# A change to a kernel

A Trainium2 kernel in raw Bass. Each change is traced through the code before it is run; then its result is given, and at the end why.

## The inputs

From the reference program:

~~~python
D_MODEL = 1024
BATCH = 1
SEQ = 256
DEPTH = 1
DEC_BATCH = 8
DEC_SEQ = 1
PAST_LEN = 2048
PAGE_SIZE = 128
HEAD_DIM = 64
ATTN_WIDTH = D_MODEL // 2
ATTN_HEADS = ATTN_WIDTH // HEAD_DIM
IDX_HEADS = 8
IDX_DIM = 64
TOPK_MAX = 256
Q_BLOCK = 128
POOL_WIDTH = D_MODEL - ATTN_WIDTH
POOL_WINDOWS = (2, 4, 8, 16)
POOL_GROUPS = len(POOL_WINDOWS)
POOL_CG = POOL_WIDTH // POOL_GROUPS
POOL_MAX = max(POOL_WINDOWS)
MIX_WIDTH = ATTN_WIDTH + POOL_WIDTH
IN_SPLITS = (ATTN_WIDTH, HEAD_DIM, HEAD_DIM, POOL_WIDTH, IDX_HEADS * IDX_DIM, IDX_DIM, IDX_HEADS)
IN_WIDTH = sum(IN_SPLITS)
N_MEM = 256
MEM_HEADS = 4
MEM_HEAD_DIM = D_MODEL // 8
N_EXPERTS = 32
TOP_K = 4
D_FF = D_MODEL
SWIGLU_LIMIT = 7.0
SWIGLU_ALPHA = 1.702
ROPE_THETA = 10000.0
EPS = 1e-6
NEG = -1e30
kernel_name = 'hymba_dsa_pool_moe_decode_step'
~~~

The reference program's inputs, by name, type and shape:

~~~text
x_prompt: float32 [1, 256, 1024]
x_sample: float32 [8, 1, 1024]
mem_prompt: float32 [1, 256, 1024]
cache_k: float32 [1, 160, 128, 64]
cache_v: float32 [1, 160, 128, 64]
cache_idx_k: float32 [1, 160, 128, 64]
state_pool: float32 [1, 8, 15, 512]
cache_mem_k: float32 [1, 8, 256, 4, 128]
cache_mem_v: float32 [1, 8, 256, 4, 128]
page_table: int32 [8, 16]
norm_mix: float32 [1, 1024]
w_in: float32 [1, 1024, 1736]
pool_w: float32 [1, 4, 128, 128]
pool_scale: float32 [1, 512]
w_o: float32 [1, 1024, 1024]
norm_mem: float32 [1, 1024]
w_mq: float32 [1, 1024, 4, 128]
w_mk: float32 [1, 1024, 4, 128]
w_mv: float32 [1, 1024, 4, 128]
w_mo: float32 [1, 4, 128, 1024]
norm_ffn: float32 [1, 1024]
router_w: float32 [1, 1024, 32]
router_b: float32 [1, 32]
w_up: float32 [1, 32, 1024, 2048]
b_up: float32 [1, 32, 2048]
w_down: float32 [1, 32, 1024, 1024]
b_down: float32 [1, 32, 1024]
norm_final: float32 [1024]
~~~

## The kernel

This version passes the check below. Parts that the changes do not touch are left out, as marked.

~~~python
from contextlib import ExitStack
import numpy as np
import concourse.bass as bass
from concourse import mybir
ALU = mybir.AluOpType
ACT = mybir.ActivationFunctionType
F32 = mybir.dt.float32
BF16 = mybir.dt.bfloat16
I32 = mybir.dt.int32
AX = mybir.AxisListType
P = 128
D = 1024
KD = D // P
TP = 256
# ... lines 15 to 17 left out
HD = 64
# ... lines 19 to 33 left out
NE = 32
# ... lines 35 to 43 left out
UNIT = 2048
BODY = 30
PARTS = 6
RING = 10
def shape_constants():
    c = {}
    p = np.arange(P)
    half = HD // 2
    inv = (10000.0 ** (-np.arange(half) / half)).astype(np.float32)
# ... lines 53 to 55 left out
    c["ident"] = np.eye(P)
    c["swap"] = np.eye(P)[p ^ half]
    c["cos"] = cos.T[p % half]
    c["sin"] = sin.T[p % half] * np.where(p % HD < half, -1.0, 1.0)[:, None]
# ... lines 60 to 113 left out
GROUPS = {
    "first": ["ident", "swap", "cos", "sin", "invcnt", "state_window", "block16", "steps", "head_of_row",
# ... lines 116 to 167 left out
def build(nc, ins, outs, consts, ybuf):
    (x_prompt, x_sample, mem_prompt, cache_k, cache_v, cache_idx_k, state_pool, cache_mem_k, cache_mem_v,
     page_table, norm_mix, w_in, pool_w, pool_scale, w_o, norm_mem, w_mq, w_mk, w_mv, w_mo, norm_ffn,
     router_w, router_b, w_up, b_up, w_down, b_down, norm_final) = ins
    (y_prompt, y_sample, new_k_p, new_v_p, new_idx_k_p, new_pool_p, new_mem_k_p, new_mem_v_p,
     new_k_s, new_v_s, new_idx_k_s, new_pool_s) = outs
    with ExitStack() as ctx:
        sems = {}
        def S(name):
            if name not in sems:
                sems[name] = ctx.enter_context(nc.semaphore(name))
            return sems[name]
# ... lines 180 to 215 left out
        ident = const("ident")
# ... lines 217 to 226 left out
        UT = misc(4, 16 + NT)
# ... lines 228 to 316 left out
        gate_b = at(temp_off, 512)
        sig_b = at(temp_off + 512, 512)
        act_b = stn
        actT = at(QB_off, 4, P)
# ... lines 321 to 352 left out
        def weights(use):
            return at(2 * (use % RING) * UNIT, 2 * UNIT)
# ... lines 355 to 358 left out
        outb_l = at(7 * UNIT, 512)
        psum = ctx.enter_context(nc.psum_tensor("psum", [P, 8 * 512], F32))
        banks = [psum[:, b * 512:(b + 1) * 512] for b in range(8)]
# ... lines 362 to 366 left out
        def take(pe, *job):
# ... lines 368 to 370 left out
            return banks[bank_of(n)]
# ... lines 372 to 375 left out
        def result(eng, *job):
            n = number[job]
            eng.wait_ge(S(f"filled{bank_of(n)}"), n // 8 + 1)
            return banks[bank_of(n)]
# ... lines 380 to 386 left out
        def by_sample(v, cols):
            return v[:, 0:288].rearrange("p (s x) -> p s x", s=2)[:, :, 0:128].rearrange(
                "p s (b j) -> p s b j", j=32)[:, :, :, cols]
        def spread_queries(eng, places):
            for src, off, col in ((qiT, home(12) + 3456, 8), (qT, QB_off, 0)):
                for o, lo in places:
                    eng.tensor_copy(by_sample(at(off, 288), slice(col + o, col + 8, 2))[lo:lo + 64],
                                    src[64 * o:64 * o + 64, :, TP:NT].rearrange("p h (s b) -> p s b h", s=2)
# ... lines 395 to 400 left out
        def store_keys(pool):
# ... lines 402 to 407 left out
            for t in range(2):
                rows = slice(t * P, (t + 1) * P)
# ... lines 410 to 431 left out
        def _(sp):
            def load(dst, src, name):
                sp.dma_start(dst, src).then_inc(S(name), 16)
# ... lines 435 to 452 left out
            for e in range(TS):
                sp.dma_start(ptab_v[e:P:TS, :], page_table.rearrange("b g -> g b"),
# ... lines 455 to 464 left out
            for o in range(2):
                wait_filled(sp, "sl", 3, o)
            load(w_mk_lo, w_mk_rows[:, 0:4, :], "w_mk_lo_in")
            load(w_mk_hi, w_mk_rows[:, 4:8, :], "w_mk_hi_in")
            for m in range(5, 9):
                wait_filled(sp, "z", m)
            load(w_mv_sb, w_mv[0].rearrange("(k p) h e -> p k (h e)", p=P), "w_mv_in")
            w_o_rows = w_o[0].rearrange("(k p) n -> p k n", p=P)
            wait_filled(sp, "mk", 1)
            load(w_o_sb[:, 6:8, :], w_o_rows[:, 6:8, :], "w_o_in")
            wait_filled(sp, "pw", 3)
            load(ybias[32:64, :], b_up[0, :, 0:D], "expert_bias_in")
            load(ybias[64:96, :], b_up[0, :, D:2 * D], "expert_bias_in")
            wait_filled(sp, "pv", 1)
            load(w_o_sb[:, 0:6, :], w_o_rows[:, 0:6, :], "w_o_in")
            wait_filled(sp, "spv")
            load(w_mq_sb, w_mq[0].rearrange("(k p) h e -> p k (h e)", p=P), "w_mq_in")
            load(at(group_at["late"], width["late"]), consts["late"], "late_tables_in")
            wait_filled(sp, "spo")
            load(km_raw, cache_mem_k[0].rearrange("b (t p) h e -> p b t (h e)", p=P), "km_in")
            load(w_mo_sb, w_mo[0].rearrange("h e n -> e h n"), "w_mo_in")
            wait_filled(sp, "wo", 7)
            load(vm, cache_mem_v[0].rearrange("b (t p) h e -> p b t (h e)", p=P), "vm_in")
            def load_half(use, e, half, name):
                o = use % PARTS - 4
                src = w_down[0, bass.ds(e, 1), o * 512:(o + 1) * 512, :].rearrange("o (p c) n -> p (o c) n", c=4)
                dst = weights(use).rearrange("p (c n) -> p c n", c=4)
                sp.dma_start(dst[:, 2 * half:2 * half + 2, :], src[:, 2 * half:2 * half + 2, :]).then_inc(S(name), 16)
# ... lines 493 to 499 stand in the diff
                else:
                    o = part - 4
                    src = w_down[0, bass.ds(e, 1), o * 512:(o + 1) * 512, :].rearrange("o (p c) n -> p (o c) n", c=4)
                    sp.dma_start(dst.rearrange("p (c n) -> p c n", c=4), src).then_inc(S(name), 16)
            def part_read(n, part):
                if part == 3:
                    sp.wait_ge(S("up_full"), n + 1)
                elif part == 5:
                    sp.wait_ge(S("down_full"), n + 1)
                else:
                    sp.wait_ge(S("part_read"), n * 4 + (part + 1 if part < 3 else 4))
            wait_filled(sp, "ckT", 15)
            for use in range(2):
                load_part(use, 0)
            wait_filled(sp, "sml")
            for use in range(2, 4):
                load_part(use, 0)
            wait_filled(sp, "smv", 1)
            for use in range(4, 6):
                load_part(use, 0)
            wait_filled(sp, "mpv", 3)
            sp.wait_ge(S("stored_small"), 16 * 11)
            load_part(6, 1)
            wait_filled(sp, "omt", 1)
            load_part(7, 1)
            wait_filled(sp, "mo", 7)
            load_part(8, 1)
            wait_filled(sp, "ss", 3)
            load_part(9, 1)
            sp.wait_ge(S("list_ready"), 3)
            loops = sp.value_load(n_loops[0:1, :], min_val=1, max_val=2)
            with sp.Fori(0, loops) as j:
                for use in range(BODY * PARTS):
                    n, later = use // PARTS, use + RING
                    if use == 0 or later % PARTS == 0:
                        e = sp.value_load(item_e[0:1, bass.ds(j * BODY + later // PARTS, 1)], min_val=0, max_val=NE - 1)
                    if use == 0:
                        sp.wait_ge(S("row_read"), j + 1)
                        load_half(later, e, 0, "slot0_in")
                        part_read(j * BODY, 0)
                        load_half(later, e, 1, "slot0_in")
                        continue
                    part_read(j * BODY + n, use % PARTS)
                    load_part(later, e)
            e = sp.value_load(item_e[0:1, bass.ds(loops * BODY + 1, 1)], min_val=0, max_val=NE - 1)
            sp.wait_ge(S("row_read"), loops + 1)
            load_half(RING, e, 0, "slot0_in")
            part_read(loops * BODY, 0)
            load_half(RING, e, 1, "slot0_in")
            part_read(loops * BODY, 1)
            load_half(RING + 1, e, 0, "slot1_in")
            load_half(RING + 1, e, 1, "last_half_in")
            part_read(loops * BODY, 2)
            load(gain_fin, norm_final.rearrange("(o d) -> o d", o=1).to_broadcast([P, D]), "gain_fin_in")
            for r in range(3):
                sp.wait_ge(S("y_ready"), r + 1)
                dst = y_prompt[0, r * P:(r + 1) * P, :] if r < 2 else y_sample.rearrange("b s d -> (b s) d")
                sp.dma_start(dst, ysb[0:ROWS[r], r, :]).then_inc(S("stored_y"), 16)
            sp.wait_ge(S("stored_y"), 48)
            sp.wait_ge(S("stored_state"), 16)
        @block.gpsimd
        def _(pool):
# ... lines 562 to 566 left out
            def gather(dst, cache, col, name):
                rows = cache[0].rearrange("n (q t) d -> (n q) (t d)", q=4)
                pool.indirect_dma_start(dst, None, rows, bass.IndirectOffsetOnAxis(ap=pidx[:, col:col + 1], axis=0)
# ... lines 570 to 573 left out
            def gather_values(n):
                rows = cache_v[0].rearrange("n (e t) d -> (n e) (t d)", e=8)
                pool.indirect_dma_start(V[:, n, :], None, rows, bass.IndirectOffsetOnAxis(ap=pidx_v[:, n:n + 1], axis=0)
# ... lines 577 to 593 left out
            for half in range(2):
                wait_filled(pool, "kt", 23 + 8 * half)
                for n in range(4 - 4 * half, 8 - 4 * half):
# ... lines 597 to 605 left out
            for g in range(4):
# ... lines 607 to 609 left out
                src = UT[:, g, 0:16 + TP]
                for n in range(g + 1):
                    d = 1 << n
                    lo = 2 * d - 1
                    dst = pool_a if n % 2 == 0 else pool_b
                    linked(pool.tensor_tensor(dst[:, lo:], src[:, lo:], src[:, lo - d:16 + TP - d], ALU.add))
                    src = dst
                pool.tensor_scalar(pooled[:, g, 16:TP], src[:, 32:16 + TP], 1.0 / POOL_W[g], None, ALU.mult)
                linked(pool.tensor_tensor(pooled[:, g, 0:16], src[:, 16:32], const("invcnt", 16)[:, g, :], ALU.mult))
# ... lines 619 to 638 left out
        def _(pe):
# ... lines 640 to 642 left out
            for n in range(9):
                pe.matmul(banks[bank_of(number["xT", KD - 1])][:, 0:P], ones, ones, start=True, stop=True)
            pe.wait_ge(S("ident_in"), 16)
            for t in range(3):
                pe.wait_ge(S(f"x_in{t}"), 16)
                r = ROWS[t]
                for k in range(KD):
                    b = banks[bank_of(number["xT", k])]
                    ins = pe.transpose(b[:, t * P:t * P + r], x_nat[0:r, t, k * P:(k + 1) * P], ident[0:r, 0:r])
                    if t == 2:
                        done(ins, "xT", k)
                if t == 0:
                    pe.wait_ge(S("gains_in"), 64)
                    b = banks[bank_of(number["xT", 0])]
                    pe.transpose(b[:, 384:412], gn[0:28, :], ident[0:28, 0:28])
# ... lines 658 to 714 left out
            def turn_keys(i):
                q = i // 8
                half = i // 4 % 2
                if i % 4 == 0:
                    pe.wait_ge(S(f"raw_{'ki'[half]}{q % 2}"), 16 * (q // 2 + 1))
                b = take(pe, "kt", i)
                for j in range(4):
                    pair = 4 * (i % 4) + j
                    ins = pe.transpose(b[:, j * P:(j + 1) * P],
                                       raw[q % 2][:, half, 2 * pair:2 * pair + 2, :].rearrange("p t d -> p (t d)"), ident)
                done(ins, "kt", i)
            def sample_logits(c):
# ... lines 727 to 729 left out
                for half, qq in enumerate((QB, QBI)):
                    for s in range(2):
                        for b4 in range(4):
                            n = 4 * s + b4
                            keys = KT[c % 2][:, half, n * NPG:(n + 1) * NPG, :].rearrange("p g t -> p (g t)")
                            for o in range(2):
                                rows = slice(64 * o, 64 * o + 64)
                                ins = pe.matmul(bs[o][32 * b4:32 * b4 + 32, 0:256], qq[rows, n, :],
                                                keys[rows, :], start=(half == s == 0), stop=(half == s == 1),
                                                skip_group_check=True)
                                if half == s == 1 and b4 == 3:
# ... lines 741 to 758 left out
            for t in range(3):
                ins = pe.transpose(b[0:ROWS[t], t * 72:(t + 1) * 72], kiT[0:72, t * P:t * P + ROWS[t]],
                                   ident[0:72, 0:72])
# ... lines 762 to 781 left out
            for t in range(3):
                ins = pe.transpose(b[0:ROWS[t], t * P:(t + 1) * P], kvT[:, t * P:t * P + ROWS[t]], ident)
# ... lines 784 to 814 left out
            def turn_memory(k):
                b = take(pe, "memT", k)
                pe.wait_ge(S("mem_in"), 16)
                for j in range(2):
                    for t in range(2):
                        ins = pe.transpose(b[:, j * 256 + t * P:j * 256 + (t + 1) * P],
                                           mem_nat[:, t, (k + j) * P:(k + j + 1) * P], ident)
# ... lines 822 to 838 left out
            def turn_probs(t, kt, g):
                b = take(pe, "pT", t, kt, g)
                pe.wait_ge(S("prob_p_ready"), t + 1)
                for i in range(4):
                    ins = pe.transpose(b[:, i * P:(i + 1) * P], prob[t][:, 4 * g + i, kt * P:(kt + 1) * P], ident)
                done(ins, "pT", t, kt, g)
            def memory_product(tag, t, w, lo=0, hi=KD):
                b = take(pe, tag, t) if lo == 0 else banks[bank_of(number[tag, t])]
# ... lines 847 to 862 left out
            for g in range(4):
                ins = pe.transpose(b[0:23, g * P:(g + 1) * P], UT[:, g, 16 + 241:16 + 264], ident)
# ... lines 865 to 906 left out
            for g in range(4):
                b = take(pe, "spT", g)
                pe.wait_ge(S("exp_s"), g + 1)
                for i in range(4):
                    ins = pe.transpose(b[:, i * P:(i + 1) * P], LGj[:, 4 * g + i], ident)
# ... lines 912 to 914 left out
            done(pe.transpose(b[0:1, 0:P], LG[:, PAST:NKEY], ident), "spn")
# ... lines 916 to 936 left out
            for g in range(2):
                b = take(pe, "mkT", g)
                for i in range(2):
                    for t in range(2):
                        h = 2 * g + i
                        ins = pe.transpose(b[:, i * NM + t * P:i * NM + (t + 1) * P],
                                           mknat[:, t, h * P:(h + 1) * P], ident)
# ... lines 944 to 946 left out
            for s in range(2):
                ins = pe.transpose(b[0:HD, s * P:(s + 1) * P], spo[:, s, :], ident)
# ... lines 949 to 961 left out
            def turn_cached(i):
                b = take(pe, "ckT", i)
                n = i // 2
                for j in range(2):
                    h = 2 * (i % 2) + j
                    for t in range(2):
                        ins = pe.transpose(b[:, j * NM + t * P:j * NM + (t + 1) * P],
                                           km_raw[:, n, t, h * P:(h + 1) * P], ident)
# ... lines 970 to 1009 left out
            for t in range(2):
                for m in range(2):
                    b = take(pe, "mpT", t, m)
                    pe.wait_ge(S("mprob_ready"), t + 3)
                    for h in range(MH):
                        ins = pe.transpose(b[:, h * P:(h + 1) * P], mprob[:, t, h * NM + m * P:h * NM + (m + 1) * P],
                                           ident)
# ... lines 1017 to 1019 left out
            for m in range(2):
                ins = pe.transpose(b[:, m * P:(m + 1) * P], smp[:, m * P:(m + 1) * P], ident)
# ... lines 1022 to 1044 left out
            for s in range(2):
                b = take(pe, "omt", s)
                wait_drained(pe, "smv", s)
                for h in range(MH):
                    ins = pe.transpose(b[:, h * P:(h + 1) * P], os_[:, s, h * P:(h + 1) * P], ident)
# ... lines 1050 to 1091 left out
            for g in range(2):
                pe.wait_ge(S("xn_ready"), 2 * KD + 4 * g + 4)
                for r in range(3):
                    b = take(pe, "xr", r, g)
                    for i in range(4):
                        k = 4 * g + i
                        ins = pe.transpose(b[0:ROWS[r], i * P:(i + 1) * P], h_gain[k][:, r * P:r * P + ROWS[r]], ident)
                    done(ins, "xr", r, g)
            psx, psx_t, psa_t, psh0, psh1, pso, psy0, psy1 = banks
            pss_t = psa_t
            held = bank_of(number[("pos",)])
            assert held in (5, 6, 7)
            gate_bank, item_bank = [banks[n] for n in (2, 5, 6, 7) if n != held][:2]
            def wait_last_drained(n):
                last = max(v for v in number.values() if bank_of(v) == n)
                pe.wait_ge(S(f"drained{n}"), last // 8 + 1)
# ... lines 1108 to 1113 left out
            def bias_rows():
                for o in range(2):
                    for g, ps in enumerate((psh0, psh1)):
                        rows = slice(32 + 32 * g, 64 + 32 * g)
                        pe.matmul(ps[64 * o:64 * o + 64, :], esel[rows, :], ybias[rows, o * 512:(o + 1) * 512],
                                  start=True, stop=False, skip_group_check=True)
            def gather_samples():
                for o in range(2):
                    ins = pe.matmul(psx[64 * o:64 * o + 64, :], slot_of[0:TS, 2, :],
                                    etab[0:TS, o * 512:(o + 1) * 512], start=False, stop=True, skip_group_check=True)
                ins.then_inc(S("xe_full"), 1)
            def turn_tokens(nth):
                pe.wait_ge(S("xe_copied"), nth)
                for c in range(4):
                    ins = pe.transpose(psx_t[:, c * P:(c + 1) * P], xe[:, c * P:(c + 1) * P], ident)
                ins.then_inc(S("xet_full"), 1)
            def turn_slots(src):
                for r in range(3):
# ... lines 1132 to 1140 stand in the diff
                for i, ps in enumerate(spread_banks):
                    c = 4 * half + i
                    ins = pe.matmul(ps[:, 0:NT], outb[:, c * P:(c + 1) * P], ST[:, :], start=True, stop=True)
                    if i % 2 == 1:
                        ins.then_inc(S("y_full"), 1)
            def part_here(j, use):
                first = use % RING == 0
                extra = 16 if first and use >= RING else 0
                pe.wait_ge(S(f"slot{use % RING}_in"), j * (16 * BODY * PARTS // RING + (16 if first else 0))
                           + 16 * (use // RING + 1) + extra)
            def up_rows(w, g, k):
                lhs = xeT[:, k % 4, 64 * (k // 4):64 * (k // 4) + 64]
                ps = (psh0, psh1)[g]
                for o in range(2):
                    ins = pe.matmul(ps[64 * o:64 * o + 64, :], lhs,
                                    w[:, k % 2, g * 1024 + o * 512:g * 1024 + (o + 1) * 512],
                                    start=False, stop=(k == 7), skip_group_check=True)
                return ins
            def finished_rows(n, pair, half):
                if half == 0:
                    pe.wait_ge(S("rows_out"), n + 1)
                    pe.wait_ge(S("rows_out2"), n + 1)
                else:
                    pe.wait_ge(S("y_added"), pair * 4 + 2)
                spread_rows(half)
            def up_product(j, i, n, pair, spreads):
                pe.wait_ge(S("xet_copied"), n + 1)
                for part in range(3):
                    use = i * PARTS + part
                    part_here(j, use)
                    w = weights(use).rearrange("p (c n) -> p c n", c=2)
                    for k in (2 * part, 2 * part + 1):
                        for g in range(2):
                            ins = up_rows(w, g, k)
                        if i == 0 and k == 0:
                            ins.then_inc(S("row_read"), 1)
                        if k % 2:
                            ins.then_inc(S("part_read"), 1)
                            if spreads and part < 2:
# ... lines 1180 to 1185 stand in the diff
                        ins = up_rows(w, g, k)
                    ins.then_inc(S(name), 1)
            def down_rows(w, k):
                lhs = actT[:, k % 4, 64 * (k // 4):64 * (k // 4) + 64]
                for o in range(2):
                    ins = pe.matmul(pso[64 * o:64 * o + 64, :], lhs, w[:, k % 4, o * 512:(o + 1) * 512],
                                    start=(k == 0), stop=(k == 7), skip_group_check=True)
                return ins
            def down_part(j, i, half, ks):
                use = i * PARTS + 4 + half
                if ks[0] % 4 == 0:
                    part_here(j, use)
                w = weights(use).rearrange("p (c n) -> p c n", c=4)
                for k in ks:
                    ins = down_rows(w, k)
                if ks[-1] % 4 == 3:
                    ins.then_inc(S(("part_read", "down_full")[half]), 1)
            def expert(j, i, n, pair, early=False):
# ... lines 1204 to 1206 left out
                gather_prompts(n + 2)
                pe.wait_ge(S("gate_ready"), n + 1)
                pe.wait_ge(S("up_clipped"), n + 1)
                bias_rows()
                gather_samples()
                pe.wait_ge(S("act_ready"), n + 1)
                pe.wait_ge(S("st_copied"), pair + 1)
                turn_activations()
                turn_tokens(n + 2)
                pe.wait_ge(S("actt_copied"), n + 1)
                down_part(j, i, 0, (0, 1, 2, 3))
                if i % 2 == 1:
                    pe.wait_ge(S("gated_ready"), n + 1)
                    turn_slots(gated)
                elif not early:
                    pe.wait_ge(S("xet_copied"), n + 2)
                    finished_rows(n, pair, 0)
                down_part(j, i, 1, (4, 5, 6, 7))
# ... lines 1225 to 1233 stand in the diff
                w, ps = ROWS[r], tiles[r][0]
                for o in range(2):
                    rows = slice(64 * o, 64 * o + 64)
                    pe.matmul(ps[0:w, o * 512:(o + 1) * 512], ST[rows, r * P:r * P + w], outb[rows, 0:512],
                              start=False, stop=False, skip_group_check=True)
            def last_expert(j, n, pair):
                pe.wait_ge(S("xet_copied"), n + 1)
                for part in range(4):
# ... lines 1242 to 1249 stand in the diff
                    ins.then_inc(S("part_read" if part < 3 else "up_full"), 1)
                    if part == 0:
                        pe.wait_ge(S("gated_ready"), n + 1)
                        turn_slots(gated)
                        pe.wait_ge(S("y_added"), pair * 4 + 4)
                        turn_residual(0)
                    elif part == 1:
                        turn_residual(1)
                        pe.wait_ge(S("st_copied"), pair + 2)
                        turn_slots(gated_l)
                pe.wait_ge(S("rows_out"), n + 1)
# ... lines 1261 to 1271 stand in the diff
            pe.wait_ge(S("expert_bias_in"), 32)
            pe.wait_ge(S("first_esel"), 1)
            wait_last_drained(3)
            wait_last_drained(4)
            bias_rows()
            b = take(pe, "pos")
            pe.wait_ge(S("masks_ready"), 1)
            pe.matmul(b[:, 0:96], const("before"), maskr.rearrange("p r e -> p (r e)"), start=True, stop=False,
                      skip_group_check=True)
            for r in range(3):
                pe.matmul(b[:, 96:128], ones, maskr[:, r, :], start=False, stop=(r == 2), skip_group_check=True)
            pe.matmul(b[:, 32:96].rearrange("p (a e) -> p a e", a=2), ones,
                      maskr[:, 0:1, :].to_broadcast([P, 2, NE]), start=False, stop=False, skip_group_check=True)
            done(pe.matmul(b[:, 64:96], ones, maskr[:, 1, :], start=False, stop=True, skip_group_check=True), "pos")
            for n in range(8):
                if n not in (3, 4, held):
                    wait_last_drained(n)
            gather_prompts(1)
            gather_samples()
            pe.wait_ge(S("list_ready"), 1)
            loops = pe.value_load(n_loops[0:1, :], min_val=1, max_val=2)
            pe.wait_ge(S("gates_ready"), 1)
            for r in range(3):
                ins = pe.transpose(gate_bank[0:NE, r * P:r * P + ROWS[r]], meta[0:ROWS[r], r, 1, :],
                                   ident[0:ROWS[r], 0:ROWS[r]])
            ins.then_inc(S("gates_turned"), 1)
            turn_tokens(1)
            pe.wait_ge(S("items_found"), 2)
            pe.matmul(item_bank[:, 0:LIST], ones, diag_e, start=True, stop=True)
            pe.matmul(item_bank[:, 128:128 + LIST], ones, diag[:, 0:LIST], start=True, stop=True
                      ).then_inc(S("items_spread"), 1)
            pe.wait_ge(S("down_bias_in"), 16)
            wait_drained(pe, "pos")
            with pe.Fori(0, loops) as j:
                for i in range(BODY):
                    expert(j, i, j * BODY + i, j * (BODY // 2) + i // 2)
# ... lines 1308 to 1313 stand in the diff
                if r == 2:
                    spread_before_last(2)
                for o in range(2):
                    ins = pe.matmul(ps[0:w, o * 512:(o + 1) * 512], ST_l[64 * o:64 * o + 64, r * P:r * P + w],
                                    outb_l[64 * o:64 * o + 64, :], start=False, stop=True, skip_group_check=True)
                ins.then_inc(S("y_sum"), 1)
        @block.scalar
        def _(act):
            def copy(out, in_, *job):
                ins = act.activation(out, in_, ACT.Copy)
                if job:
                    ins.then_inc(drained(*job), 1)
                return ins
            def squares(n, tag):
                act.activation(stat[:, 60:61], stat[:, 61:62], ACT.Sqrt)
                for m in range(KD):
                    wait_drained(act, tag, m)
                    act.activation(xnT[:, m, :], hT[:, m, :], ACT.Square).then_inc(S("squares"), 1)
                    if n == 3:
                        act.activation(h_gain[m], hT[:, m, :], ACT.Copy, scale=gains[:, 16 + m:17 + m]
# ... lines 1334 to 1349 left out
            for k in range(KD):
                b = result(act, "xT", k)
                act.activation(xnT[:, k, :], b[:, 0:NT], ACT.Copy, scale=gains[:, k:k + 1]).then_inc(S("xn_ready"), 1)
            def keep_z(m):
# ... lines 1354 to 1356 left out
                elif m == 4:
                    copy(kvT, b[:, 0:NT], "z", m)
                elif m in ROPED:
# ... lines 1360 to 1441 left out
            def scale_probs(t):
                act.wait_ge(S("sums_inverted"), t + 1)
                for h in range(NH):
                    ins = act.activation(prob[t][:, h, :], prob[t][:, h, :], ACT.Copy,
# ... lines 1446 to 1466 left out
            for g in range(4):
                b = result(act, "pw", g)
                act.activation(mixT[:, 4 + g, :], b[:, 0:NT], ACT.Copy, scale=gains[:, 24 + g:25 + g]
# ... lines 1470 to 1491 left out
            act.activation(spo, b[:, 0:2 * HD].rearrange("p (s d) -> p s d", s=2), ACT.Copy, scale=stat[:, 2:3]
# ... lines 1493 to 1552 left out
            for r, g in ((2, 0), (0, 1), (0, 0), (2, 1), (1, 0), (1, 1)):
# ... lines 1554 to 1558 left out
                act.activation(out.rearrange("p (c q) -> p c q", c=4), b[0:w, :].rearrange("p (q c) -> p c q", c=4),
                               ACT.Copy, scale=rstd_t[0:w, r:r + 1]).then_inc(drained("xr", r, g), 1)
            def copy_tokens(nth):
                act.wait_ge(S("xe_full"), nth)
                act.activation(xe, banks[0][:, :], ACT.Copy).then_inc(S("xe_copied"), 1)
            def copy_turned(nth):
                act.wait_ge(S("xet_full"), nth)
                act.activation(xeT.rearrange("p c q -> p (c q)"), banks[1][:, :], ACT.Copy).then_inc(S("xet_copied"), 1)
            act.wait_ge(S("top_ready"), 1)
            for r in range(3):
                w = ROWS[r]
                act.activation(expr[0:w, r, :], lgr[0:w, r, :], ACT.Exp, bias=stat[0:w, r:r + 1]).then_inc(S("exp_r"), 1)
            copy_tokens(1)
            copy_turned(1)
            act.wait_ge(S("gates_turned"), 1)
            act.wait_ge(S("zeroed"), 7)
            gate_bank = [banks[n] for n in (2, 5, 6, 7) if n != bank_of(number[("pos",)])][0]
            act.activation(ST[0:NE, :], gate_bank[0:NE, 0:NT], ACT.Copy).then_inc(S("st_copied"), 1)
            act.wait_ge(S("list_ready"), 3)
            loops = act.value_load(n_loops[0:1, :], min_val=1, max_val=2)
            def turn_out(dst, n):
                act.wait_ge(S("st_full"), n + 1)
                act.activation(dst, banks[2][:, 0:NT], ACT.Copy).then_inc(S("st_copied"), 1)
            def expert(b, n, pair, last, own_rows=True):
                if last:
                    turn_out(ST, pair)
                    turn_out(ST_l, pair + 1)
                act.wait_ge(S("gate_ready"), n + 1)
# ... lines 1587 to 1594 stand in the diff
                    turn_out(ST, pair)
                if own_rows:
                    act.wait_ge(S("down_full"), n + 1)
                    if b == 0:
                        act.wait_ge(S("y_full"), pair * 4 + 4)
                    act.activation(outb[64 * b:64 * b + 64, 512:1024], banks[5][64:128, :], ACT.Copy
                                   ).then_inc(S("rows_out2"), 1)
            with act.Fori(0, loops) as j:
                for i in range(BODY):
                    expert(i % 2, j * BODY + i, j * (BODY // 2) + i // 2, False)
# ... lines 1605 to 1610 stand in the diff
                act.wait_ge(S("y_sum"), r + 1)
                act.activation(ysb[0:w, r, :], psum[0:w, lo * 512:lo * 512 + D], ACT.Square,
                               accum_out=stat[0:w, 48 + r:49 + r]).then_inc(S("ysq"), 1)
                act.wait_ge(S("ysq"), r + 1)
                act.activation(stat[0:w, 54 + r:55 + r], stat[0:w, 48 + r:49 + r], ACT.Sqrt, bias=stat[0:w, 61:62],
                               scale=1.0 / D).then_inc(S("ystd"), 1)
        @block.vector
        def _(dve):
            steps = [0]
            def step():
                steps[0] += 1
                return 1
            def link(ins):
                steps[0] += 1
                ins.then_inc(S("dve_step"), 1)
                dve.wait_ge(S("dve_step"), steps[0])
            def scale_tokens(gain, factor):
                for k in range(KD):
                    ins = dve.scalar_tensor_tensor(out=xnT[:, k, :], in0=hT[:, k, :], scalar=gains[:, gain + k:gain + k + 1],
# ... lines 1630 to 1662 left out
            for r in range(3):
                dve.tensor_scalar(xdiag[:, r, :], ident, stat[:, 56 + r:57 + r], None, ALU.mult
# ... lines 1665 to 1677 left out
            def rotate(m):
# ... lines 1679 to 1685 left out
                if m in (4, 13):
                    own, rest = (kvT, slice(64, P)) if m == 4 else (kiT, slice(64, 72))
# ... lines 1688 to 1743 left out
            for t in range(2):
# ... lines 1745 to 1747 left out
                for n in range(TOPK_P // 8):
                    src = a if n == 0 else x
                    link(dve.max(top8, src))
                    if n < TOPK_P // 8 - 1:
                        link(dve.match_replace(x, top8, src, -FMAX))
# ... lines 1753 to 1790 left out
            def beside_round(r):
                if r in (0, 1):
                    take_logits(1, r)
                elif r == 2:
                    max_logits(1, 0, 4)
                    invert_sums(0)
                elif r == 3:
                    max_logits(1, 1, 4).then_inc(S("max_p"), 1)
                elif r == 5:
                    invert_sums(1)
                elif r == 6:
# ... lines 1802 to 1812 left out
            need, below, upper, part, offset, row_cnt = (small[:, n:n + 1] for n in (8, 9, 10, 11, 12, 13))
# ... lines 1814 to 1820 left out
            dve.tensor_scalar(part, b[:, 0:1], -8.5, sign, ALU.add, ALU.mult).then_inc(drained("cnt", 0), 1)
# ... lines 1822 to 1825 left out
            link(dve.tensor_scalar(bits, part, -0.5, float(1 << ROUNDS[0]), ALU.add, ALU.mult))
# ... lines 1827 to 1844 left out
            dve.tensor_scalar(part, below, 2.0, -1.0, ALU.mult, ALU.add).then_inc(S("dve_step"), step())
            link(dve.tensor_scalar(need, below, -float(NKEY), float(TOPK_S), ALU.mult, ALU.add))
            b = result(dve, "ge")
            dve.tensor_scalar(offset, b[:, 0:1], part, need, ALU.mult, ALU.add).then_inc(drained("ge"), 1)
# ... lines 1849 to 1876 left out
            for o in range(2):
                ins = dve.tensor_copy(mixT[64 * o:64 * o + 64, 0:4, TP:NT].rearrange("p h (s b) -> p h s b", s=2),
                                      by_sample(b, slice(o, 8, 2))[0:HD].rearrange("p s b h -> p h s b"))
# ... lines 1880 to 2012 left out
            last = overc[:, nj * NE - 1:nj * NE]
            link(dve.tensor_scalar(stat[:, 43:44], last, 1.0, 1.0, ALU.is_ge, ALU.add))
# ... lines 2015 to 2020 left out
            dve.tensor_scalar(stat[:, 42:43], last, const("item_no"), None, ALU.is_lt).then_inc(S("item_e"), 1)
# ... lines 2022 to 2024 left out
            dve.tensor_scalar(diag_e, ident[:, 0:LIST], stat[:, 40:41], None, ALU.mult).then_inc(S("items_found"), 1)
            dve.tensor_scalar(diag, ident, stat[:, 41:42], None, ALU.mult).then_inc(S("items_found"), 1)
            dve.wait_ge(S("items_spread"), 1)
            b = [banks[n] for n in (2, 5, 6, 7) if n != bank_of(number[("pos",)])][1]
# ... lines 2029 to 2033 left out
            def link_ge(name, ins, value):
                ins.then_inc(S(name), 1)
                dve.wait_ge(S(name), value)
            def take_item(nth, e):
                link_ge("cur_step", dve.tensor_copy(cur, meta[:, :, :, bass.ds(e, 1)].rearrange("p r g o -> p r (g o)")),
                        nth * 2 - 1)
                link_ge("cur_step", dve.tensor_scalar(posb, cur[:, :, 0], base[:, bass.ds(nth - 1, 1)], None,
                                                      ALU.subtract), nth * 2)
            def assign_slots(nth, e):
                dve.tensor_scalar(esel, const("part32", SLOTS), item_x[:, bass.ds(nth - 1, 1)], None, ALU.is_equal)
# ... lines 2044 to 2048 left out
            def gate_slots(dst, half):
                for r in range(3):
                    ins = dve.tensor_scalar(dst[:, r, half * SLOTS:(half + 1) * SLOTS], const("iota64"), posb[:, r:r + 1],
# ... lines 2052 to 2059 left out
            def activate(n):
                dve.wait_ge(S("gate_full"), n + 1)
                dve.tensor_scalar(gate_b, banks[3], 7.0, None, ALU.min).then_inc(S("gate_ready"), 1)
                dve.wait_ge(S("gate_ready"), n + 1)
                dve.wait_ge(S("sig_ready"), n + 1)
                dve.tensor_tensor(gate_b, gate_b, sig_b, ALU.mult).then_inc(S("gated_act"), 1)
                dve.wait_ge(S("up_full"), n + 1)
                link_ge("up_clipped", dve.tensor_scalar(act_b, banks[4], 7.0, -7.0, ALU.min, ALU.max), n + 1)
                dve.wait_ge(S("gated_act"), n + 1)
                turned = "p (q c) -> p c q"
                dve.scalar_tensor_tensor(out=sig_b.rearrange("p (c q) -> p c q", c=4), in0=act_b.rearrange(turned, c=4),
                                         scalar=1.0, in1=gate_b.rearrange(turned, c=4), op0=ALU.add, op1=ALU.mult
                                         ).then_inc(S("act_ready"), 1)
            def expert(b, n, pair):
                e = dve.value_load(item_e[0:1, bass.ds(n + 2, 1)], min_val=0, max_val=NE - 1)
                activate(n)
# ... lines 2076 to 2085 left out
                dve.wait_ge(S("down_full"), n + 1)
                dve.tensor_copy(outb[64 * b:64 * b + 64, 0:512], banks[5][0:64, :]).then_inc(S("rows_out"), 1)
# ... lines 2088 to 2091 left out
            take_item(1, 0)
            gate_slots(gated, 0).then_inc(S("gated_ready"), 1)
            dve.wait_ge(S("xe_full"), 1)
            dve.wait_ge(S("gated_ready"), 1)
            assign_slots(2, 1)
            dve.wait_ge(S("down_bias_in"), 16)
            dve.sem_inc(S("rows_out"), 1)
            dve.sem_inc(S("rows_out2"), 1)
            loops = dve.value_load(n_loops[0:1, :], min_val=1, max_val=2)
            with dve.Fori(0, loops) as j:
                for i in range(BODY):
                    expert(i % 2, j * BODY + i, j * (BODY // 2) + i // 2)
            for m in range(4):
                add_rows(loops * (BODY // 2), m)
            activate(loops * BODY)
            dve.wait_ge(S("xe_full"), loops * BODY + 2)
            dve.tensor_copy(gated[:, :, SLOTS:2 * SLOTS], gated[:, :, 0:SLOTS])
            for half in range(2):
                ins = gate_slots(gated_l, half)
# ... lines 2111 to 2119 stand in the diff
                dve.wait_ge(S("ystd"), r + 1)
                link(dve.reciprocal(stat[0:w, 57 + r:58 + r], stat[0:w, 54 + r:55 + r]))
                dve.scalar_tensor_tensor(out=ysb[0:w, r, :], in0=psum[0:w, lo * 512:lo * 512 + D],
                                         scalar=stat[0:w, 57 + r:58 + r], in1=gain_fin[0:w, :], op0=ALU.mult,
                                         op1=ALU.mult).then_inc(S("y_ready"), 1)
_INS = ["x_prompt", "x_sample", "mem_prompt", "cache_k", "cache_v", "cache_idx_k", "state_pool", "cache_mem_k",
        "cache_mem_v", "page_table", "norm_mix", "w_in", "pool_w", "pool_scale", "w_o", "norm_mem", "w_mq", "w_mk",
        "w_mv", "w_mo", "norm_ffn", "router_w", "router_b", "w_up", "b_up", "w_down", "b_down", "norm_final"]
_OUTS = [(1, TP, D), (TS, 1, D), (1, 1, TP, HD), (1, 1, TP, HD), (1, 1, TP, HD), (1, 1, 15, 512),
         (1, 1, NM, MH, P), (1, 1, NM, MH, P), (1, TS, 1, HD), (1, TS, 1, HD), (1, TS, 1, HD), (1, TS, 15, 512)]
def kernel(**inputs):
    import concourse.bacc as _bacc
    from concourse.bass_utils import run_bass_kernel_spmd as _run
    nc = _bacc.Bacc("TRN2", target_bir_lowering=False, num_devices=1)
    arrays, ins, outs, consts = {}, [], [], {}
    for name in _INS:
        a = np.ascontiguousarray(inputs[name])
        arrays[f"in_{name}_dram"] = a
# ... lines 2138 to 2149 left out
~~~

## The check

Each version is built for the chip and then run in the instruction-level simulator with its race detector on. The run must end, and the outputs must be finite and agree with the reference within bounds. A version can fail by a data race, a semaphore race, a deadlock, NaN or inf, wrong values, a read of memory that it has not written, or a refusal by the build. The simulator fills memory that was never written with NaN and refuses most reads of bytes that still belong to an earlier tile.

## Change 1, to the kernel above

~~~diff
--- before.py
+++ after.py
@@ -493,7 +493,12 @@
             def load_part(use, e):
                 part = use % PARTS
                 dst, name = weights(use), f"slot{use % RING}_in"
-                if part < 4:
+                if use % (BODY * PARTS) == PARTS + 3:
+                    src = w_up[0, bass.ds(e, 1), 512:1024, :].rearrange("o (p c) n -> p (o c) n", c=4)
+                    dst = dst.rearrange("p (c n) -> p c n", c=2)
+                    sp.dma_start(dst[:, 0:1, :], src[:, 2:3, :]).then_inc(S(name), 16)
+                    sp.dma_start(dst[:, 1:2, :], src[:, 3:4, :]).then_inc(S("up_end_in"), 16)
+                elif part < 4:
                     o, c = part // 2, 2 * (part % 2)
                     src = w_up[0, bass.ds(e, 1), o * 512:(o + 1) * 512, :].rearrange("o (p c) n -> p (o c) n", c=4)
                     sp.dma_start(dst.rearrange("p (c n) -> p c n", c=2), src[:, c:c + 2, :]).then_inc(S(name), 16)
@@ -1132,9 +1137,9 @@
                     w = ROWS[r]
                     ins = pe.transpose(psa_t[:, r * P:r * P + w], src[0:w, r, :], ident[0:w, 0:w])
                 ins.then_inc(S("st_full"), 1)
-            def turn_activations():
-                for c in range(4):
-                    ins = pe.transpose(psa_t[:, c * P:(c + 1) * P], sig_b[:, c * P:(c + 1) * P], ident)
+            def turn_activations(cs=range(4), bank=psa_t):
+                for c in cs:
+                    ins = pe.transpose(bank[:, c * P:(c + 1) * P], sig_b[:, c * P:(c + 1) * P], ident)
                 ins.then_inc(S("actt_full"), 1)
             spread_banks = (psy0, psy1, psx, psx_t)
             def spread_rows(half):
@@ -1180,6 +1185,8 @@
                                 finished_rows(n, pair, part)
                 use = i * PARTS + 3
                 part_here(j, use)
+                if i == 1:
+                    pe.wait_ge(S("up_end_in"), 16 * j + 16)
                 w = weights(use).rearrange("p (c n) -> p c n", c=2)
                 for g, name in enumerate(("gate_full", "up_full")):
                     for k in (6, 7):
@@ -1225,9 +1232,9 @@
                 if i % 2 == 0 and not early:
                     finished_rows(n, pair, 1)
             tiles = [(psum[:, 0:1024], 0), (psum[:, 6 * 512:8 * 512], 1), (psum[:, 3 * 512:5 * 512], 2)]
-            def turn_residual(r):
+            def turn_residual(r, ks=range(KD)):
                 w, ps = ROWS[r], tiles[r][0]
-                for k in range(KD):
+                for k in ks:
                     pe.matmul(ps[0:w, k * P:(k + 1) * P], hT[:, k, r * P:r * P + w], ident, is_transpose=True,
                               start=(k % 4 == 0), stop=False, skip_group_check=True)
             def spread_before_last(r):
@@ -1242,8 +1249,9 @@
                     use = PARTS + part
                     part_here(j, use)
                     w = weights(use).rearrange("p (c n) -> p c n", c=2)
-                    for g, k in ([(0, 6), (0, 7), (1, 6), (1, 7)] if part == 3 else
-                                 [(g, k) for k in (2 * part, 2 * part + 1) for g in range(2)]):
+                    for k, g in ((2 * part, 0), (2 * part, 1), (2 * part + 1, 0), (2 * part + 1, 1)):
+                        if (k, g) == (7, 0):
+                            pe.wait_ge(S("up_end_in"), 16 * j + 16)
                         ins = up_rows(w, g, k)
                         if (g, k) == (0, 7):
                             ins.then_inc(S("gate_full"), 1)
@@ -1261,11 +1269,15 @@
                 for r in range(2):
                     spread_before_last(r)
                 pe.wait_ge(S("st_copied"), pair + 3)
-                pe.wait_ge(S("act_ready"), n + 1)
-                turn_activations()
-                turn_residual(2)
+                for half in range(2):
+                    pe.wait_ge(S("act_ready"), n + 1 + half)
+                    turn_activations((2 * half, 2 * half + 1), (psa_t, psh1)[half])
+                turn_residual(2, range(4))
                 pe.wait_ge(S("actt_copied"), n + 1)
-                down_part(j, 1, 0, (0, 1, 2, 3))
+                down_part(j, 1, 0, (0, 1))
+                pe.wait_ge(S("actt_copied"), n + 2)
+                turn_residual(2, range(4, KD))
+                down_part(j, 1, 0, (2, 3))
                 down_part(j, 1, 1, (4, 5))
                 pe.wait_ge(S("last_half_in"), 16)
                 down_part(j, 1, 1, (6, 7))
@@ -1308,6 +1320,7 @@
             expert(loops, 0, loops * BODY, loops * (BODY // 2), early=True)
             last_expert(loops, loops * BODY + 1, loops * (BODY // 2))
             pe.wait_ge(S("rows_out"), loops * BODY + 3)
+            pe.wait_ge(S("rows_out2"), loops * BODY + 2)
             pe.wait_ge(S("st_copied"), loops * (BODY // 2) + 3)
             for ps, r in tiles:
                 w = ROWS[r]
@@ -1587,8 +1600,11 @@
                 act.activation(sig_b, gate_b, ACT.Sigmoid, scale=1.702).then_inc(S("sig_ready"), 1)
                 if not last:
                     copy_tokens(n + 2)
-                act.wait_ge(S("actt_full"), n + 1)
-                act.activation(actT.rearrange("p c q -> p (c q)"), banks[2], ACT.Copy).then_inc(S("actt_copied"), 1)
+                for half in range(2 if last else 1):
+                    cols = slice(256 * half, 256 * half + 256) if last else slice(0, 512)
+                    act.wait_ge(S("actt_full"), n + 1 + half)
+                    act.activation(actT.rearrange("p c q -> p (c q)")[:, cols], banks[4 if half else 2][:, cols], ACT.Copy
+                                   ).then_inc(S("actt_copied"), 1)
                 if not last:
                     copy_turned(n + 2)
                 if b == 1 and not last:
@@ -1605,6 +1621,8 @@
             expert(0, loops * BODY, loops * (BODY // 2), False, own_rows=False)
             expert(1, loops * BODY + 1, loops * (BODY // 2), True, own_rows=False)
             act.activation(stat[:, 60:61], stat[:, 40:41], ACT.Sqrt)
+            act.wait_ge(S("down_full"), loops * BODY + 2)
+            act.activation(outb_l[:, 256:512], banks[5][:, 256:512], ACT.Copy).then_inc(S("rows_out2"), 1)
             act.wait_ge(S("eps_set"), 1)
             for r, lo in enumerate((0, 6, 3)):
                 w = ROWS[r]
@@ -2111,9 +2129,24 @@
             ins.then_inc(S("gated_ready"), 1)
             dve.wait_ge(S("down_full"), loops * BODY + 1)
             dve.tensor_copy(outb[:, 0:512], banks[5]).then_inc(S("rows_out"), 1)
-            activate(loops * BODY + 1)
+            n = loops * BODY + 1
+            dve.wait_ge(S("gate_full"), n + 1)
+            dve.tensor_scalar(gate_b, banks[3], 7.0, None, ALU.min).then_inc(S("gate_ready"), 1)
+            dve.wait_ge(S("up_full"), n + 1)
+            link_ge("up_clipped", dve.tensor_scalar(act_b, banks[4], 7.0, -7.0, ALU.min, ALU.max), n + 1)
+            dve.wait_ge(S("gate_ready"), n + 1)
+            dve.wait_ge(S("sig_ready"), n + 1)
+            dve.tensor_tensor(gate_b, gate_b, sig_b, ALU.mult).then_inc(S("gated_act"), 1)
+            dve.wait_ge(S("gated_act"), n + 1)
+            turned = "p (q c) -> p c q"
+            for half in range(2):
+                cs = slice(2 * half, 2 * half + 2)
+                dve.scalar_tensor_tensor(out=sig_b.rearrange("p (c q) -> p c q", c=4)[:, cs],
+                                         in0=act_b.rearrange(turned, c=4)[:, cs], scalar=1.0,
+                                         in1=gate_b.rearrange(turned, c=4)[:, cs], op0=ALU.add, op1=ALU.mult
+                                         ).then_inc(S("act_ready"), 1)
             dve.wait_ge(S("down_full"), loops * BODY + 2)
-            dve.tensor_copy(outb_l, banks[5]).then_inc(S("rows_out"), 1)
+            dve.tensor_copy(outb_l[:, 0:256], banks[5][:, 0:256]).then_inc(S("rows_out"), 1)
             dve.wait_ge(S("gain_fin_in"), 16)
             for r, lo in enumerate((0, 6, 3)):
                 w = ROWS[r]
~~~

### Trace

1. The hunks in order.
- `load_part`: a use with `use % 180 == 9` is split into two DMAs, on `slot9_in` and the new `up_end_in`.
- `turn_activations`: takes a column list and a bank.
- `up_product`: at `i == 1` it also waits on `up_end_in`.
- `turn_residual`: takes a `k` range.
- `last_expert`, first part: product order becomes (k, g), with a wait at (7, 0).
- `last_expert`, second part: activations turn in halves through banks 2 and 4, and residual 2 and the down product are split.
- PE tail: a new wait on `rows_out2`.
- ACT `expert`: the last call copies `actT` in halves.
- ACT tail: a new copy of `banks[5][:, 256:512]` to `outb_l`.
- DVE tail: `activate` is written out, with two halves and two `act_ready` increments. The `outb_l` copy shrinks to columns 0:256.

2. Which uses take the split? The prologue calls `load_part(9, 1)`. In the loop `later` runs 10 to 189, so only 189 matches. That is 16 on `up_end_in` before the loop and 16 more per trip. PE waits for `16 * j + 16`: 16 in trip 0, 32 in trip 1, and `16 * loops + 16` in `last_expert`, which matches. Use 9 is part 3 of expert 1, so `PARTS + 3` meets only `i == 1`.

3. Can the next increment of `up_end_in` overlap an unfinished one? Use 189 is issued after `part_read` for use 179, behind that trip's final `down_full`. PE passed the trip's `up_end_in` wait far earlier. Only one such DMA is in flight. `slot9_in` still gets 16 per fill, so `part_here` keeps its counts.

4. Are the bytes the same? The old part 3 has `o = 1, c = 2` and loads `src[:, 2:4, :]`. The new DMAs put chunks 2 and 3 in `dst[:, 0:1, :]` and `dst[:, 1:2, :]`. `up_rows` reads `w[:, k % 2, ...]`: k = 6 needs the first, k = 7 the second. The last expert waits only at `(k, g) == (7, 0)`, and k = 6 is covered by `slot9_in`. Reuse of slot 9 waits on `up_full`, after every k = 7 read.

5. Order in `last_expert`: parts 0 to 2 keep their order. Part 3 runs (6,0), (6,1), (7,0), (7,1). `gate_full` fires on (7,0), when bank 3 is finished, and `up_full` on (7,1). PE then writes bank 4 while DVE reads bank 3: separate banks.

6. DVE tail, n = loops*30 + 1. It clips bank 3 to `gate_b`, waits for `up_full`, clips bank 4 to `act_b` through `link_ge`, waits for `gate_ready` and `sig_ready`, multiplies, and waits for `gated_act`. The two final operations write `sig_b` columns 0:256 and 256:512. The waits cover each read after write, and the multiply that reads `sig_b` is complete before it is overwritten. `act_ready` reaches n + 1 and n + 2, the values PE awaits.

7. Halves of the transpose. PE half 0 writes bank 2 columns 0:256 after `st_copied` reaches pair + 3, so the `ST_l` copy has left bank 2. PE half 1 writes bank 4 columns 256:512. DVE's read of bank 4 precedes `act_ready`. PE reading `sig_b` columns 0:256 while DVE writes 256:512 touches disjoint bytes. ACT reads bank 2 while PE writes bank 4, which are different banks. `actt_full` goes to n + 1 and n + 2, and ACT waits for those same values.

8. Does residual 2 strike bank 4 too soon? `tiles[2]` covers banks 3 and 4. `range(4)` writes bank 3, which DVE finished before `act_ready`. `range(4, KD)` writes bank 4 only after `pe.wait_ge(S("actt_copied"), n + 2)`, when ACT has read it. Its k = 4 has `start=True`, so the bits in bank 4 are cleared first. It closes.

9. Down product. k = 0, 1 need `actT` chunks 0 and 1, ready at `actt_copied` n + 1. k = 2, 3 come after n + 2. `down_part(..., (0, 1))` performs `part_here`, and `(2, 3)` gives the single `part_read` increment. k = 4, 5 reuse chunks 0 and 1. Bank 5's accumulation is started only at k = 0, and the transposes between use bank 4.

10. `rows_out2`: DVE gives 1 initially and ACT gives loops*30 in the loop. The two trailing calls have `own_rows=False`, and the new copy makes loops*30 + 2, PE's value. `rows_out` still reaches loops*30 + 3. ACT needs only `down_full`, which PE raises before its new wait, so there is no cycle. `outb_l` columns 0:512 are both written before PE reads them.

11. `outb_l` lies at `7 * UNIT`, inside slot 3. Its last load is use 183, read by the expert at i = 0 after the loop. ACT's write waits on `down_full` of the following expert, so that read is over.

12. Who reads bank 5 at the end? DVE: `dve.wait_ge(S("down_full"), loops * BODY + 2)`, then `tensor_copy(outb_l[:, 0:256], banks[5][:, 0:256])`. ACT: `act.wait_ge(S("down_full"), loops * BODY + 2)`, then `banks[5][:, 256:512]`. Both are released by the same increment. Before it, ACT has only a one-column `Sqrt` left and DVE has nothing, so both stand waiting while PE runs k = 4 to 7. No semaphore goes between ACT and DVE.

13. Do disjoint columns make this safe? Both reads cover all 128 partitions, hence all four quadrants of bank 5. The Trainium skill's PSUM page says any two different engines on one bank and quadrant collide, ScalarE read with VectorE read included, at disjoint columns too; colliding readers mostly get wrong data. The loop's sharing of bank 5 is different: DVE takes `banks[5][0:64, :]` and ACT `banks[5][64:128, :]`, so the quadrants differ. Columns do not separate what partitions did.

14. Can one copy finish before the other begins? They leave on one increment and each streams 256 columns. The short `Sqrt` is earlier in ACT's queue and its operands are long ready. Overlap is the normal schedule, and nothing rules it out.

15. Weighing. The split load, the half transposes, the `actT` halves and every count close. The remaining fault is the unordered pair of reads of bank 5 by ACT and DVE in the same quadrants. If the detector looks only at overlapping bytes or at writes, two reads would pass; that is the main doubt. By the PSUM rule it is a bank conflict, so the forecast is a race at the final `outb_l` copy, with no earlier fault met.

Verdict before the run: it fails with a data race (chance of passing: 42 in 100).

### Result

The version failed with a data race.

~~~text
PsumBankConflict: PSUM bank conflict (core 0): Activation READ(psum) and the earlier DVE READ(psum) both use PSUM bank 5, partitions 0-31, and nothing orders them: the earlier instruction is DVE instruction #866 and engine Activation is only synchronized with DVE instructions through #865.
Prior Instruction I-11122 : DVE TensorCopy wait:S[down_full]>=R[DVE_tmp_11098] out=[dt.float32@mem_set+14336:[[53208, 128], [1, 256]]] in=[dt.float32@psum_set+2560:[[4096, 128], [1, 256]]]  update:S[rows_out]++1
Current Instruction I-8050 : ACT Activation wait:S[down_full]>=R[Activation_tmp_8022] out=[dt.float32@mem_set+14592:[[53208, 128], [1, 256]]] in=[dt.float32@psum_set+2816:[[4096, 128], [1, 256]], 0, 1, 0] func=ActivationFunctionType.Copy  update:S[rows_out2]++1
Prior Instruction Traceback:
  File
~~~

## Trying a fix

Steps 12 to 14 found it: DVE #866 reads `psum_set+2560`, Activation `psum_set+2816`, both bank 5, all 128 partitions, both released by `down_full`. Activation knows DVE only through #865. The copies need disjoint quadrants, as in the loop, so both engines still share them.

~~~diff
--- before.py
+++ after.py
@@ -1623,5 +1623,5 @@
             act.activation(stat[:, 60:61], stat[:, 40:41], ACT.Sqrt)
             act.wait_ge(S("down_full"), loops * BODY + 2)
-            act.activation(outb_l[:, 256:512], banks[5][:, 256:512], ACT.Copy).then_inc(S("rows_out2"), 1)
+            act.activation(outb_l[64:128, :], banks[5][64:128, :], ACT.Copy).then_inc(S("rows_out2"), 1)
             act.wait_ge(S("eps_set"), 1)
             for r, lo in enumerate((0, 6, 3)):
@@ -2147,5 +2147,5 @@
                                          ).then_inc(S("act_ready"), 1)
             dve.wait_ge(S("down_full"), loops * BODY + 2)
-            dve.tensor_copy(outb_l[:, 0:256], banks[5][:, 0:256]).then_inc(S("rows_out"), 1)
+            dve.tensor_copy(outb_l[0:64, :], banks[5][0:64, :]).then_inc(S("rows_out"), 1)
             dve.wait_ge(S("gain_fin_in"), 16)
             for r, lo in enumerate((0, 6, 3)):
~~~

DVE now reads quadrants 0 and 1 of bank 5 and ACT reads quadrants 2 and 3, so the reads cannot conflict. Together they still fill `outb_l`, and PE waits for both through unchanged counts: `rows_out` at loops*30 + 3 and `rows_out2` at loops*30 + 2. No wait is added, so no deadlock arises. The remaining risk is a second fault in the final tail or the split transposes, which the first report could have hidden. Chance of passing: 90 in 100.

The patched version passed the check.

The run confirms that the two final reads of bank 5 no longer conflict and that nothing else in the check was hidden behind them; the patched version was not run on a chip. The patch cures the fault without adding a wait. ACT and DVE may still copy at the same time, and both counts stay as they were. It gives up only the division by columns. Disjoint quadrants were not strictly needed, as the try has it: a semaphore that orders one copy after the other would also have removed this conflict, at the price of an added wait.

## Why change 1 failed

The deciding rule is on the Trainium skill's PSUM page: two engines on one bank and one 32-partition quadrant collide even at disjoint columns, two reads included.

Before the change, DVE alone made this final copy with `dve.tensor_copy(outb_l, banks[5])`, so no second reader existed.

By that page a chip would be harmed if the streams overlap: it raises `PSUM_COLLISION`, and colliding reads mostly return wrong data. The chip is not run.

The trace in hindsight. Steps 12 to 14 decided it, and they hold.

The result settles the doubt in step 15: the detector does object to two reads at disjoint columns. The patched version keeps the split load, the half transposes and the halved `actT` copy, which supports, for the simulator, the closings in steps 2 to 9. It also keeps ACT's copy and PE's new wait, so the run agrees with the `rows_out2` count in step 10. Step 11 rested on `at`, whose definition is left out.

To carry over. When a copy out of a PSUM bank is divided between ScalarE and VectorE, check that the parts lie in different 32-partition quadrants or that a semaphore orders them; disjoint columns do not suffice, even for two reads.
